# A change to a kernel

A Trainium2 kernel in raw Bass. Each change is traced through the code before it is run; then its result is given, and at the end why.

## The inputs

From the reference program:

~~~python
D_MODEL = 2048
BATCH = 1
SEQ = 256
DEPTH = 1
MIX_WIDTH = D_MODEL
ATTN_WIDTH = MIX_WIDTH // 2
LRU_WIDTH = MIX_WIDTH - ATTN_WIDTH
HEAD_DIM = 64
N_Q_HEADS = ATTN_WIDTH // HEAD_DIM
N_KV_HEADS = 4
Q_PER_KV = N_Q_HEADS // N_KV_HEADS
WINDOW = 128
BLOCK = 128
ROPE_THETA = 10000.0
LRU_BLOCK = 64
N_LRU_BLOCKS = LRU_WIDTH // LRU_BLOCK
CONV_WIDTH = 4
CONV_PAD_LEFT = 2
CONV_PAD_RIGHT = CONV_WIDTH - 1 - CONV_PAD_LEFT
LRU_C = 8.0
PEER_HEADS = 8
PEER_QDIM = 256
PEER_HALF = PEER_QDIM // 2
N_KEYS = 128
N_EXPERTS = N_KEYS * N_KEYS
PEER_TOPK = 16
PEER_CHUNK = 128
EPS = 1e-6
NEG = -1e30
Q_COLS = N_Q_HEADS * HEAD_DIM
KV_COLS = N_KV_HEADS * HEAD_DIM
IN_COLS = Q_COLS + 2 * KV_COLS + 2 * LRU_WIDTH
MLA_HEADS = 8
Q_LORA = 512
KV_LORA = 512
QK_NOPE = 128
QK_ROPE = 64
V_DIM = 128
Q_BLOCK = 128
DIL_HEADS = 8
DIL_DIM = 128
DIL_PATTERNS = ((128, 1), (512, 4), (2048, 16))
DIL_BLOCK = 64
N_BRANCH = 2
D_FF = -(-8 * D_MODEL // (3 * 256)) * 256
RMS_EPS = 1e-6
def setup_inputs(seed=0):
    out = dict(first_inputs(seed))
    for name, value in second_inputs(seed + 1).items():
        if name != "x":
            out[name + "_2"] = value
    return out
def setup_inputs(seed=0):
    import zlib
    import numpy as np
    out = dict(_drawn_inputs(seed))
    spreads = {}
    factors = {'sink': 8.0,
     'fwd_ba': 8.0,
     'fwd_bx': 8.0,
     'bwd_ba': 8.0,
     'bwd_bx': 8.0,
     'g_attn_out': 4.418,
     'g_lru_out': 5.018,
     'g_ffn': 8.0,
     'g_mix_2': 2.932,
     'b_gate_2': 8.0,
     'g_cq_2': 8.0,
     'g_ckv_2': 6.142,
     'g_q_nope_2': 8.0,
     'g_q_rope_2': 8.0,
     'g_k_nope_2': 8.0,
     'g_k_rope_2': 8.0,
     'g_q_dil_2': 8.0,
     'g_k_dil_2': 8.0,
     'g_ffn_2': 5.591}
    for name, (base, spread) in spreads.items():
        noise = np.random.default_rng([zlib.crc32(name.encode()), seed]).standard_normal(out[name].shape)
        drawn = base * np.exp(spread * noise) if base else spread * noise
        out[name] = __import__('jax').numpy.asarray(drawn.astype(out[name].dtype))
    for name, factor in factors.items():
        out[name] = (out[name] * factor).astype(out[name].dtype)
    return out
~~~

## The kernel

This version passes the check below. Parts that the changes do not touch are left out, as marked.

~~~python
from contextlib import ExitStack
import math
import numpy as np
import concourse.bass as bass
from concourse import mybir
F32 = mybir.dt.float32
F32R = mybir.dt.float32r
U32 = mybir.dt.uint32
ALU = mybir.AluOpType
ACT = mybir.ActivationFunctionType
AX = mybir.AxisListType
P = 128
S = 256
NB = S // P
D = 2048
KT = D // P
# ... lines 17 to 24 left out
PH = 8
TOPK = 16
NE = PH * TOPK
# ... lines 28 to 40 left out
ROWS = [("sink", NQ), ("g_q_nope_2", NOPE), ("g_q_rope_2", ROPE), ("g_k_nope_2", NOPE),
        ("g_k_rope_2", ROPE), ("g_q_dil_2", 128), ("g_k_dil_2", 128), ("iota", N_KEYS)]
def offsets(table):
    at, out = 0, {}
# ... lines 45 to 50 left out
class Engine:
# ... lines 52 to 54 left out
    def wait(self, *marks):
        for m in marks:
            if m is None:
                continue
            if isinstance(m, list):
# ... lines 60 to 62 left out
            if self.met.get(sem.name, 0) < value:
                self.met[sem.name] = value
                self.steps.append(lambda e, sem=sem, value=value: e.wait_ge(sem, value))
    def do(self, fn, *after):
        self.wait(*after)
        if self.chained and self.count:
            self.wait((self.sem, self.count))
        self.count += 1
        self.steps.append(lambda e: fn(e).then_inc(self.sem, 1))
        return (self.sem, self.count)
    def quiet(self, fn, *after):
        self.wait(*after)
        self.steps.append(fn)
    def mark(self):
        return (self.sem, self.count)
    def dma(self, out, in_, counter, *after):
        self.wait(*after)
        counter[1] += 16
        self.steps.append(lambda e: e.dma_start(out, in_).then_inc(counter[0], 16))
# ... lines 82 to 85 left out
class Side:
    def __init__(self):
        self.live = []
    def add(self, stage, rate=1, delay=0):
        self.live.append([stage, rate, delay])
    def step(self):
        for entry in list(self.live):
# ... lines 93 to 100 left out
        for _ in main:
            self.step()
    def finish(self):
        while self.live:
            self.step()
class Ready(list):
    def __init__(self):
        self.groups = {}
    def put(self, group, mark):
        self.append(mark)
        self.groups.setdefault(group, []).append(mark)
    def of(self, tile):
        return self.groups[tile // 4]
def build(nc, A, G_dram, out):
    ctx = ExitStack()
    with ctx:
# ... lines 117 to 119 left out
        act, dve, pool = (Engine(sem(n), chained=True) for n in ("act_done", "dve_done", "pool_done"))
        base = (nc.sbuf_base + 63) // 64 * 64
        used = {}
        def at(name, offset, shape, dt=F32):
            size = 4 * int(np.prod(shape[1:]))
            used[name] = (offset, offset + size)
            assert base + offset + size <= nc.sbuf_usable_end, (name, offset, size)
            return nc.alloc_sbuf_tensor_at(name, shape, dt, offset=base + offset)
        KB = 1024
# ... lines 129 to 137 left out
        WR = HHL + 32 * KB
        PH0 = WR + 64 * KB
# ... lines 140 to 154 left out
        def columns(n):
            a = small_at[0]
            small_at[0] += n
            assert small_at[0] <= 640, small_at
            return small[:, a:a + n]
# ... lines 160 to 162 left out
        def take(kind, n=None):
# ... lines 164 to 168 left out
            assert False, "all banks are held"
        def pe_wait_bank(i):
            assert bank_free[i] is not None
# ... lines 172 to 179 left out
        class Weights:
# ... lines 181 to 195 left out
            def split(self):
# ... lines 197 to 199 left out
                while self.n_load <= i:
# ... lines 201 to 205 left out
                b = dve.do(lambda e: e.tensor_tensor(lo, raw, hi.bitcast(F32), ALU.subtract),
# ... lines 207 to 210 left out
            def next(self):
                i = self.n_used
                self.n_used += 1
                while self.n_split < min(i + N_SPLIT, len(self.chunks)):
# ... lines 215 to 223 left out
        def gemm_rows(ws, a_hi, a_lo, ready, tiles, n_out, consume, width=BANK):
            per = WCH // width
            for n in range(n_out):
# ... lines 227 to 230 left out
                while c0 < tiles:
# ... lines 232 to 234 left out
                    for b in range(NB):
                        for k in range(k_here):
# ... lines 237 to 239 left out
                            cut = slice(k * width, (k + 1) * width)
                            tok = slice(b * P, (b + 1) * P)
# ... lines 242 to 252 left out
                    yield
        def gemm_cols(ws, a_hi, a_lo, ready, tiles, n_out, consume):
            per = WCH // (P * tiles)
            for n in range(n_out):
# ... lines 257 to 261 left out
                for t in range(tiles):
                    pe.wait(ready.of(t))
                    cut = slice(((n % per) * tiles + t) * P, ((n % per) * tiles + t + 1) * P)
# ... lines 265 to 273 left out
                yield
        def power_mean(ss, n, width, *after):
            v, half, r = columns(n), columns(n), columns(n)
            m = dve.do(lambda e: e.tensor_scalar(v, ss, 1.0 / width, EPS, ALU.mult, ALU.add), *after)
            k = pool.do(lambda e: e.memset(half, -0.5))
            return r, pool.do(lambda e: e.tensor_tensor(r, v, half, ALU.pow), m, k)
        def norm_rows(src, dst, gain, width, *after, blocks=range(NB)):
            marks = []
            for b in blocks:
                ss = columns(1)
                m = act.do(lambda e, b=b, ss=ss: e.activation(dst(b), src(b), ACT.Square, accum_out=ss), *after)
                r, m = power_mean(ss, 1, width, m)
                marks.append(dve.do(lambda e, b=b, r=r: e.scalar_tensor_tensor(
                    out=dst(b), in0=src(b), scalar=r, in1=gain, op0=ALU.mult, op1=ALU.mult), m))
            return marks
        QUARTERS = [slice(q * BANK, (q + 1) * BANK) for q in range(D // BANK)]
        def square_of(b, q, sums, *after):
            cut = QUARTERS[q]
            return act.do(lambda e: e.activation(xn[:, b, cut], x[:, b, cut], ACT.Square,
                                                 accum_out=sums[:, q:q + 1]), *after)
        def norm_to_columns(sums, squared, gain_in, out_marks, hi, lo, *after, free=None):
            scale = {}
            for b in range(NB):
                ss = columns(1)
                m = dve.do(lambda e, ss=ss, b=b: e.tensor_reduce(ss, sums[b], AX.X, ALU.add), squared[b])
                scale[b] = power_mean(ss, 1, D, m)
            return rows_to_columns(scale, [gain_in, *after], out_marks, hi, lo, free=free)
        def rows_to_columns(scale, after, out_marks, hi, lo, before=None, free=None):
            rows_of = [{}, {}]
            def make_rows(q):
                cut = QUARTERS[q]
                for b in range(NB):
                    r, m = scale[b]
                    m = [m, before(b, q) if before else None]
                    rows_of[b][q] = dve.do(lambda e, b=b, r=r: e.scalar_tensor_tensor(
                        out=xn[:, b, cut], in0=x[:, b, cut], scalar=r, in1=g_row[:, cut],
                        op0=ALU.mult, op1=ALU.mult), m, after)
# ... lines 311 to 319 left out
        def flip_steps(out_marks, src, hi, lo, tiles, marks, free=None, plain=None, blocks=range(NB), kind="side",
                       first=0, last=None):
            for t0 in range(first, tiles if last is None else last, 4):
                for b in blocks:
# ... lines 324 to 332 left out
                    tok = slice(b * P, (b + 1) * P)
                    if plain is not None:
# ... lines 335 to 338 left out
                        yield
# ... lines 340 to 342 left out
                    d = dve.do(lambda e, got=got, t0=t0, n=n, tok=tok: e.tensor_tensor(
                        lo[:, t0:t0 + n, tok], got, hi[:, t0:t0 + n, tok].bitcast(F32), ALU.subtract), a)
                    bank_free[i] = [a, d]
                    out_marks.put(t0 // 4, d)
                    yield
        def attention(score, bias, sink, value, dv, dst, sbuf_s, sbuf_pt, state, ready):
            pe.wait(ready)
            halves = []
            for pair in range(2):
# ... lines 352 to 356 left out
                halves.append((i, m))
            got = []
            for pair, (i, m) in enumerate(halves):
                d = bias(sbuf_s, pair, psum[i], m, state["s_free"])
                bank_free[i] = [d]
                got.append(d)
            top, neg, tot, rec = columns(4), columns(4), columns(4), columns(4)
            m = dve.do(lambda e: e.tensor_reduce(top, sbuf_s[:], AX.X, ALU.max), got)
            if sink is not None:
                top2 = columns(4)
# ... lines 367 to 369 left out
            m = dve.do(lambda e: e.tensor_scalar(neg, top2, -1.0, None, ALU.mult), m)
            if sink is not None:
                away, ex, tot2 = columns(4), columns(4), columns(4)
                m = dve.do(lambda e: e.tensor_tensor(away, sink, neg, ALU.add), m)
            yield
            es = None
            for j in range(4):
                es = act.do(lambda e, j=j: e.activation(sbuf_s[:, j, :], sbuf_s[:, j, :], ACT.Exp,
                                                        bias=neg[:, j:j + 1], accum_out=tot[:, j:j + 1]), m)
            if sink is not None:
                es2 = act.do(lambda e: e.activation(ex, away, ACT.Exp), m)
            yield
            copies = []
            for pair in range(2):
# ... lines 384 to 397 left out
                copies.append(c)
            state["s_free"] = [m]
            yield
            if sink is not None:
                inv = dve.do(lambda e: e.tensor_tensor(tot2, tot, ex, ALU.add), es2, es)
            else:
                tot2, inv = tot, es
            inv = dve.do(lambda e: e.reciprocal(rec, tot2), inv)
# ... lines 406 to 415 left out
            d = dve.do(lambda e: e.tensor_tensor(dst, o_ps, rec.unsqueeze(2).broadcast_to([P, 4, dv]), ALU.mult),
                       m, inv, state.get("out_free"))
            bank_free[i] = [d]
            state["out"].append(d)
            yield
        def rope_rows(src, dst, heads, b, tmp, ready, bank_mark=None):
            cos = rope_t[:, b, 0, :].unsqueeze(1).broadcast_to([P, heads, 64])
            sin = rope_t[:, b, 1, :].unsqueeze(1).broadcast_to([P, heads, 64])
            t0, t1 = tmp
            a = dve.do(lambda e: e.tensor_tensor(t0, src, cos, ALU.mult), ready)
            dve.do(lambda e: e.tensor_tensor(t1[:, :, 0:32], src[:, :, 32:64], sin[:, :, 0:32], ALU.mult), ready)
            c = dve.do(lambda e: e.tensor_tensor(t1[:, :, 32:64], src[:, :, 0:32], sin[:, :, 32:64], ALU.mult))
            return c, dve.do(lambda e: e.tensor_tensor(dst, t0, t1, ALU.add), a, c)
        o = PH0
# ... lines 430 to 470 left out
        for _ in range(N_RAW):
# ... lines 472 to 476 left out
        first_sums, h_ready = [columns(1) for _ in range(NB)], Ready()
        m0 = act.do(lambda e: e.activation(xn[:, 0, :], x[:, 0, :], ACT.Square, accum_out=first_sums[0]), x_in[0])
        m1 = dve.do(lambda e: e.tensor_tensor_reduce(
            out=xn[:, 1, :], in0=x[:, 1, :], in1=x[:, 1, :], scale=1.0, scalar=0.0,
            op0=ALU.mult, op1=ALU.add, accum_out=first_sums[1]), x_in[1])
        norm_to_columns(first_sums, [m0, m1], [gain, ident_in], h_ready, h_hi, h_lo)
        act.wait(consts_in)
        dve.wait(consts_in)
        side = Side()
        rec_marks = []
        def take_rec(n, ps, m):
# ... lines 488 to 490 left out
            m = act.do(lambda e: e.activation(c, ps, ACT.Identity, bias=col("conv_b", n), scale=tap(2)), m)
            for w, out_at, in_at in ((0, slice(2, S), slice(0, S - 2)), (1, slice(1, S), slice(0, S - 1)),
                                     (3, slice(0, S - 1), slice(1, S))):
                m = dve.do(lambda e, w=w, o_=out_at, i_=in_at: e.scalar_tensor_tensor(
                    out=c[:, o_], in0=ps[:, i_], scalar=tap(w), in1=c[:, o_], op0=ALU.mult, op1=ALU.add), m)
            rec_marks.append(m)
# ... lines 497 to 499 left out
        def softplus(d):
# ... lines 501 to 503 left out
            m = act.do(lambda e: e.activation(t[0], t[0], ACT.Exp, scale=-1.0), m)
            m = dve.do(lambda e: e.tensor_scalar(t[0], t[0], 1.0, None, ALU.add), m)
            m = act.do(lambda e: e.activation(t[0], t[0], ACT.Ln), m)
            n = dve.do(lambda e: e.tensor_scalar(t[1], lam, -1.0, 0.0, ALU.mult, ALU.max), consts_in)
            m = dve.do(lambda e: e.tensor_tensor(t[1], t[1], t[0], ALU.add), m, n)
            k = dve.do(lambda e: e.tensor_scalar(t[2], t[1], 8.0, None, ALU.mult), m)
            m = dve.do(lambda e: e.tensor_scalar(t[3], t[1], -8.0, None, ALU.mult), m)
            return t[2], t[3], [k, m]
        def recurrence():
# ... lines 513 to 531 left out
            def gates_of_tile(k, free):
# ... lines 533 to 535 left out
                act.do(lambda e: e.activation(R[:, k % 4, :], psum[i][:, 0:S], ACT.Sigmoid, bias=col(ba, n)), m, free)
                a = act.do(lambda e: e.activation(I[:, k % 4, :], psum[i][:, S:2 * S], ACT.Sigmoid, bias=col(bx, n)), m)
# ... lines 538 to 544 left out
            yield
            free = h_ready
            for r, (d, part) in enumerate(rounds):
# ... lines 548 to 553 left out
                yield
# ... lines 555 to 559 left out
                for k in range(4):
                    m_a = act.do(lambda e, k=k, s=s_neg[:, t0 + k:t0 + k + 1]: e.activation(
                        R[:, k, :], R[:, k, :], ACT.Exp, scale=s), m_t)
                yield
                m = dve.do(lambda e: e.tensor_scalar(Q, T, 1.0, None, ALU.add), m_t, free)
                m = dve.do(lambda e: e.reciprocal(Q, Q), m)
                m_q = dve.do(lambda e: e.tensor_tensor(T, T, Q, ALU.mult), m)
                m_c = pool.do(lambda e, t0=t0: e.tensor_tensor(I, I, c_cols[:, t0:t0 + LT // 2, :], ALU.mult), m_i)
                yield
                m_s = act.do(lambda e: e.activation(T, T, ACT.Sqrt, scale=2.0), m_q)
                yield
                m = dve.do(lambda e: e.tensor_tensor(I, I, T, ALU.mult), m_c, m_s)
                for k in range(4):
                    if d == 0:
                        f = dve.do(lambda e, k=k, t0=t0: e.tensor_tensor_scan(
                            h_sum[:, t0 + k, :], R[:, k, :], I[:, k, :], 0.0, ALU.mult, ALU.add), m, m_a)
                    else:
                        f = dve.do(lambda e, k=k: e.tensor_tensor_scan(
                            Q[:, k, ::-1], R[:, k, ::-1], I[:, k, ::-1], 0.0, ALU.mult, ALU.add), m, m_a)
# ... lines 579 to 582 left out
                lru_done.append(f)
# ... lines 584 to 586 left out
                yield
        qkv_marks = {"q": [[], []], "k": [[], []], "v": []}
        def take_qkv(n, b, ps, m):
            n = n - 1
            if n >= 0:
# ... lines 592 to 594 left out
                qkv_marks["q"][b].append(r)
# ... lines 596 to 599 left out
            qkv_marks["k"][b].append(r2)
            v = act.do(lambda e: e.activation(v_rows[:, b, :, :].rearrange("p h d -> p (h d)"), ps[:, 256:512],
                                              ACT.Copy), m)
            qkv_marks["v"].append(v)
# ... lines 604 to 606 left out
        def attention_1(b):
            for g in range(NKV):
                att[b]["out_free"] = list(q_ready.of(2 * g))
                def score(j, ps, g=g):
                    hh = 4 * g + j
                    at_p = slice(HD * (hh % 2), HD * (hh % 2) + HD)
                    return lambda e: e.matmul(ps, q_cols[at_p, hh // 2, b * P:(b + 1) * P],
                                              k_cols[at_p, g, :], start=True, stop=True)
                def bias(sb, pair, ps, m, free):
                    mask = window[:, (1 - b) * P:(1 - b) * P + S].unsqueeze(1).broadcast_to([P, 2, S])
                    return dve.do(lambda e: e.scalar_tensor_tensor(
                        out=sb[:, pair::2, :], in0=ps[:].rearrange("p (j s) -> p j s", j=2),
                        scalar=HD ** -0.5, in1=mask, op0=ALU.mult, op1=ALU.add), m, free, win_in)
                yield from attention(
                    score, bias, row("sink")[:, 4 * g:4 * g + 4],
# ... lines 622 to 624 left out
        def take_gate(n, ps, m):
            m = act.do(lambda e: e.activation(gate_c[:, n, :], ps, ACT.Copy), m, rope_gone)
            gate_marks.append(m)
            return [m]
        gate_marks = []
        side.add(recurrence(), delay=4)
# ... lines 631 to 634 left out
        def flip_q(part):
            marks = [[qkv_marks["q"][b][part]] for b in range(NB)]
            yield from flip_steps(q_ready, lambda b, t: q_rows[:, b, t * P:(t + 1) * P], None, None, NQ // 2,
                                  marks, plain=q_cols, first=4 * part, last=4 * part + 4)
        step = 0
        for _ in gemm_rows(ws, h_hi, h_lo, h_ready, KT, 3, take_qkv):
# ... lines 641 to 645 left out
            if step == 11:
                side.add(attention_1(0))
                side.add(attention_1(1), delay=2)
            side.step()
        rope_gone = [dve.mark()]
        side.add(flip_q(1), delay=1)
        side.beside(gemm_cols(ws, h_hi, h_lo, h_ready, KT, LT, take_gate))
        h_free = [pe.mark()]
        while len(lru_done) < 4:
# ... lines 655 to 658 left out
        m = dve.do(lambda e: e.tensor_tensor(ylru[:], gate_c[:], h_sum[:], ALU.mult), lru_done, m)
        m2 = act.do(lambda e: e.activation(h_sum[:], ylru[:], ACT.Square), m)
# ... lines 661 to 665 left out
        pe.wait(m2, k)
# ... lines 667 to 669 left out
        m = dve.do(lambda e, i=i: e.tensor_scalar(rs_bc[:], psum[i][:, 0:S], 1.0 / LW, EPS, ALU.mult, ALU.add), m3, k)
        bank_free[i] = [m]
        m = act.do(lambda e: e.activation(rs_bc[:], rs_bc[:], ACT.Sqrt), m)
        m = dve.do(lambda e: e.reciprocal(rs_bc[:], rs_bc[:]), m)
        side.step()
        ylru_ready = Ready()
        for t4 in (0, 4):
            for t in range(t4, t4 + 4):
                m1 = dve.do(lambda e, t=t: e.scalar_tensor_tensor(
                    out=ylru[:, t, :], in0=ylru[:, t, :], scalar=col("g_lru_out", t), in1=rs_bc[:],
                    op0=ALU.mult, op1=ALU.mult), m, m2)
            part, to = slice(t4, t4 + 4), slice(T0 + t4, T0 + t4 + 4)
            a = act.do(lambda e, part=part, to=to: e.activation(h_hi[:, to, :], ylru[:, part, :], ACT.Copy), m1, h_free)
            d = dve.do(lambda e, part=part, to=to: e.tensor_tensor(
                h_lo[:, to, :], ylru[:, part, :], h_hi[:, to, :].bitcast(F32), ALU.subtract), a, h_free)
# ... lines 685 to 687 left out
        def add_and_square(sums, squared, *after):
            def consume(n, b, ps, m):
                m = add_to_x(n, b, ps, m)
                squared[b].append(square_of(b, n, sums[b], m, *after))
                return m
            return consume
        g_att = at("g_att", o + 36 * KB, [P, AW])
        y_rows = at("y_rows", SCR, [P, NB, AW])
        g_att_in = sp.dma(g_att[:], A["g_attn_out"], gain_sem, lru_done)
        y_ready = Ready()
        def finish_attention():
            while len(att[0]["out"]) < NKV or len(att[1]["out"]) < NKV:
                yield
            marks = norm_rows(lambda b: q_rows[:, b, :], lambda b: y_rows[:, b, :], g_att[:], AW,
                              att[0]["out"], att[1]["out"], g_att_in, lru_done)
            yield
            yield from flip_steps(y_ready, lambda b, t: y_rows[:, b, t * P:(t + 1) * P], h_hi, h_lo, T0, marks,
                                  free=h_free)
        side.add(finish_attention(), rate=2)
        side.beside(gemm_rows(ws, h_hi[:, T0:KT, :], h_lo[:, T0:KT, :], ylru_ready, LT, D // BANK, add_to_x))
        side.finish()
        gone = [dve.mark(), act.mark(), pe.mark(), pool.mark()]
        gain = load_gain("g_ffn", gone)
        sums, squared = [columns(4) for _ in range(NB)], [[], []]
        for _ in gemm_rows(ws, h_hi, h_lo, y_ready, T0, D // BANK, add_and_square(sums, squared, gone)):
            pass
        h_free = [pe.mark()]
        f_ready = Ready()
        xn_rows = norm_to_columns(sums, squared, gain, f_ready, h_hi, h_lo, free=h_free)
        gone = [gone, h_free]
        acts_free = [gone, gone]
        hid_e = [at("hid_e_hi", PH0, [P, PT, S], F32R), at("hid_e_lo", PH0 + 16 * KB, [P, PT, S], F32R)]
        acts = [at(f"acts{i}", PH0 + (32 + 16 * i) * KB, [P, PT, S]) for i in range(2)]
        g_part = at("g_part", SCR, [P, S, PT])
        o = PH0
        sub_k = at("sub_k", o, [P, 2 * PH, N_KEYS])
        scores1 = at("scores1", o + 8 * KB, [P, 2 * PH, N_KEYS])
        scores0 = at("scores0", o + 16 * KB, [P, 2, N_KEYS])
        qp = [at(f"qp{i}", o + 17 * KB + KB * i, [P, S]) for i in range(2)]
        o += 19 * KB
# ... lines 728 to 737 stand in the diff
        hot1 = [at(f"hot1_{i}", PH0 + 512 * i, [P, N_KEYS]) for i in range(N_HOT)]
        hot2 = [at(f"hot2_{i}", SCR + 16 * KB + 512 * i, [P, N_KEYS]) for i in range(N_HOT)]
        stage = [at(f"g_stage{i}", SCR + 8 * KB * i, [P, PARTS, PT, PT]) for i in range(2)]
        subk_sem = [sem("sub_k_in"), 0]
        subk_in = sp.dma(sub_k[:], A["sub_k"], subk_sem, gone)
        score_marks = {}
        def top16(values, src, indices, after):
            m = dve.do(lambda e: e.max(values[:, 0:8], src), after)
            m = dve.do(lambda e: e.max_index(indices[:, 0:8], values[:, 0:8], src), m)
            m = dve.do(lambda e: e.match_replace(src, values[:, 0:8], src, -3e38), m)
            m = dve.do(lambda e: e.max(values[:, 8:16], src), m)
            return dve.do(lambda e: e.max_index(indices[:, 8:16], values[:, 8:16], src), m)
        def route_half(b, n):
            src = scores0[:, n % 2, :] if b == 0 else scores1[:, n, :]
            return top16(val[:, b, n, :], src, idx[:, b, n, :], [score_marks[n], gone])
        def route_head(b, h):
# ... lines 754 to 780 stand in the diff
        def take_pq(n, ps, m):
            q_in[n] = act.do(lambda e: e.activation(qp[n % 2][:], ps, ACT.Copy), m, qp_free[n % 2])
            return [q_in[n]]
        def score_half(n):
            q, i = qp[n % 2], take("side")
            pe_wait_bank(i)
            pe.wait(q_in[n], subk_in)
            for b in range(NB):
                fn = lambda e, b=b: e.matmul(psum[i][:, b * P:(b + 1) * P], q[:, b * P:(b + 1) * P],
                                             sub_k[:, n, :], start=True, stop=True)
                k = pe.do(fn) if b else pe.quiet(fn)
            qp_free[n % 2] = [k]
            act.do(lambda e: e.activation(scores0[:, n % 2, :], psum[i][:, 0:P], ACT.Copy), k, gone,
                   routed0.get(n - 2))
            c = act.do(lambda e: e.activation(scores1[:, n, :], psum[i][:, P:2 * P], ACT.Copy), k, gone)
            bank_free[i] = [c]
            score_marks[n] = c
# ... lines 798 to 805 stand in the diff
            if n > 1:
                route_0(n - 2)
        score_half(2 * PH - 1)
        route_0(2 * PH - 2)
        route_0(2 * PH - 1)
        scored = pe.mark()
        g_out_sem = [[sem(f"g_out{i}"), 0] for i in range(2)]
        xn_gone, turned = f_ready, {}
        stage_free = [[xn_gone], [xn_gone]]
        g_written, hot_free = [], [[xn_rows, scored] for _ in hot1]
        def turn_choices(b):
            i = take("side")
            pe_wait_bank(i)
            pe.wait(picked_of[b])
            for k in range(3):
                fn = lambda e, k=k: e.transpose(psum[i][:, k * P:(k + 1) * P], picked[:, b, k, :], ident[:])
                m = pe.do(fn) if k == 2 else pe.quiet(fn)
            turned[b] = act.do(lambda e: e.activation(
                by_choice[:, :, b * P:(b + 1) * P], psum[i][:, 0:3 * P].rearrange("p (k q) -> p k q", q=P),
                ACT.Copy), m, scored, list(routed0.values()))
            bank_free[i] = [turned[b]]
        def build_g(b):
            turn_choices(b)
            yield
            iota, hots = row("iota"), {}
            def make_hots(t):
                h = t % N_HOT
                m1 = dve.do(lambda e: e.tensor_scalar(
                    hot1[h][:], iota, by_choice[:, 0, t:t + 1], by_choice[:, 2, t:t + 1],
                    ALU.is_equal, ALU.mult), turned[b], hot_free[h])
                m2 = pool.do(lambda e: e.tensor_scalar(
                    hot2[h][:], iota, by_choice[:, 1, t:t + 1], None, ALU.is_equal), turned[b], hot_free[h])
                hots[t] = [m1, m2]
            def product(t4):
                i, s, at_t = take("side"), t4 // PT % 2, t4 % PT
                pe_wait_bank(i)
                pe.wait(hots[t4 + 3])
                for k in range(4):
                    h = (t4 + k) % N_HOT
                    fn = lambda e, h=h, k=k: e.matmul(
                        psum[i][:, k * P:(k + 1) * P], hot2[h][:], hot1[h][:], start=True, stop=True)
                    m = pe.do(fn) if k == 3 else pe.quiet(fn)
                for k in range(4):
                    hot_free[(t4 + k) % N_HOT] = [m]
                a = act.do(lambda e: e.activation(
                    stage[s][:, :, at_t:at_t + 4, :].rearrange("p a t j -> p t a j"),
                    psum[i][:].rearrange("p (t a j) -> p t a j", t=4, a=PARTS), ACT.Copy), m, stage_free[s])
                bank_free[i] = [a]
                if at_t + 4 == PT:
                    t0 = t4 + 4 - PT
                    w = sp.dma(G_dram[:, :, t0:t0 + PT, :].rearrange("a p t j -> p a t j"), stage[s][:],
                               g_out_sem[s], a)
                    stage_free[s] = [w]
                    g_written.append(w)
            for step in range(P // 8 + 1):
                t = b * P + 8 * step
                if step:
                    product(t - 8)
                    product(t - 4)
                if step < P // 8:
# ... lines 866 to 879 stand in the diff
            return sp.dma(g_part[:].rearrange("p t j -> p (t j)"),
                          G_dram[p].rearrange("p t j -> p (t j)"), g_in_sem, *after)
        def gate_steps(p, g_in, dst, free):
            a_p = acts[p % 2]
            for g in range(PT // 4):
                t4 = slice(4 * g, 4 * g + 4)
                m = dve.do(lambda e, t4=t4: e.tensor_tensor(
                    a_p[:, t4, :], a_p[:, t4, :], g_part[:, :, t4].rearrange("p t j -> p j t"), ALU.mult),
                    g_in, acts_done[p % 2])
                a = act.do(lambda e, t4=t4: e.activation(dst[0][:, t4, :], a_p[:, t4, :], ACT.Copy), m, free)
                d = dve.do(lambda e, t4=t4: e.tensor_tensor(
                    dst[1][:, t4, :], a_p[:, t4, :], dst[0][:, t4, :].bitcast(F32), ALU.subtract), a, free)
                gated[p].put(g, d)
                g_read[p] = m
                acts_free[p % 2] = [a, d]
                yield
        gated, g_read = {p: Ready() for p in range(PARTS)}, {}
        def u_products(p, gating):
            def take_u(n, ps, m):
                m = act.do(lambda e: e.activation(acts[p % 2][:, n, :], ps, ACT.Gelu_apprx_tanh), m,
                           acts_free[p % 2])
                acts_done[p % 2].append(m)
                return [m]
            next(gating, None)
            acts_done[p % 2] = []
            for n, _ in enumerate(gemm_cols(ws, h_hi, h_lo, f_ready, KT, PT, take_u)):
# ... lines 906 to 913 stand in the diff
        g_in = load_g(0, g_written)
        routing_gone = [pe.mark(), act.mark(), dve.mark(), pool.mark()]
        gf_row = at("gf_row", PH0 + 32 * KB, [P, D])
        junk = at("junk", PH0 + 40 * KB, [P, BANK])
        gf_sem = [sem("g_final_in"), 0]
        gain_next = load_gain("g_mix_2", routing_gone)
        sx, sy = [columns(4) for _ in range(NB)], [columns(4) for _ in range(NB)]
        squared = [[], []]
        def take_v(n, b, ps, m):
            return add_to_x(n, b, ps, m)
        def take_last_v(n, b, ps, m):
            cut = QUARTERS[n]
            added = add_to_x(n, b, ps, m)
            m = square_of(b, n, sx[b], added, g_read[PARTS - 1])
            m = dve.do(lambda e: e.tensor_tensor(x[:, b, cut], x[:, b, cut], gf_row[:, cut], ALU.mult), m, gf_in)
            squared[b].append(act.do(lambda e: e.activation(junk[:], x[:, b, cut], ACT.Square,
                                                            accum_out=sy[b][:, n:n + 1]), m, junk_free))
            return added
        hid_of = [hid_e] * PARTS
        hid_of[PARTS - 2] = [h_hi, h_lo]
        hid_free = routing_gone
        gating = gate_steps(0, g_in, hid_of[0], hid_free)
        for p in range(PARTS):
            if p + 2 < PARTS:
                u_products(p + 2, gating)
                for _ in gating:
                    pass
            u_end, v_before = pe.mark(), hid_free
            if p + 1 < PARTS:
                g_in = load_g(p + 1, g_read[p])
            if p + 3 == PARTS:
                side.add(gate_steps(p + 1, g_in, hid_of[p + 1], u_end))
            elif p + 2 == PARTS:
                side.add(gate_steps(p + 1, g_in, hid_of[p + 1], v_before))
                junk_free = acts_free[0]
                gf_in = sp.dma(gf_row[:], A["g_final"], gf_sem, junk_free)
            side.beside(gemm_rows(ws, *hid_of[p], gated[p], PT, D // BANK, take_last_v if p + 1 == PARTS else take_v))
            side.finish()
            hid_free = [pe.mark()]
# ... lines 953 to 956 left out
        for b in range(NB):
            tx, ty, ty_r = columns(1), columns(1), columns(1)
            m = dve.do(lambda e, b=b, tx=tx: e.tensor_reduce(tx, sx[b], AX.X, ALU.add), squared[b])
            r, m1 = power_mean(tx, 1, D, m)
            r1.append((r, m1))
            m = dve.do(lambda e, b=b, ty=ty: e.tensor_reduce(ty, sy[b], AX.X, ALU.add), squared[b])
            m = dve.do(lambda e, ty=ty, ty_r=ty_r, r=r: e.scalar_tensor_tensor(
                out=ty_r, in0=ty, scalar=r, in1=r, op0=ALU.mult, op1=ALU.mult), m, m1)
# ... lines 965 to 969 left out
        rows_to_columns(scale, gain_next, h_ready, h_hi, h_lo, before=renew_x, free=[pe.mark()])
# ... lines 971 to 975 left out
        PA = PH0
# ... lines 977 to 992 left out
        def head_norm(src, heads, width, gain_name, dst, ready):
            n = heads * width
            ss = columns(heads)
# ... lines 996 to 998 left out
            m = dve.do(lambda e: e.tensor_reduce(ss, sq, AX.X, ALU.add), a)
            c = dve.do(lambda e: e.tensor_tensor(nt, src, row(gain_name).unsqueeze(1).broadcast_to(
                [P, heads, width]), ALU.mult), a, consts_in)
            r, m = power_mean(ss, heads, width, m)
            d = dve.do(lambda e: e.tensor_tensor(dst, nt, r.unsqueeze(2).broadcast_to([P, heads, width]),
                                                 ALU.mult), m, c)
# ... lines 1005 to 1007 left out
        def take_lat(n, b, ps, m):
            ss = columns(1)
            a = act.do(lambda e: e.activation(sq_tmp[:], ps, ACT.Square, accum_out=ss), m, tmp_free[0])
            r, k = power_mean(ss, 1, QL, a)
            d = dve.do(lambda e: e.scalar_tensor_tensor(
                out=lat_rows[:, b, n, :], in0=ps, scalar=r, in1=g_lat[:, n * QL:(n + 1) * QL],
                op0=ALU.mult, op1=ALU.mult), k, lat_gain)
            lat_marks[b].append(d)
            return [a, d]
        lat_gain = sp.dma(g_lat[:], A["g_lat"], gain_sem, everything)
        for _ in gemm_rows(ws, h_hi, h_lo, h_ready, KT, 2, take_lat):
            pass
        kr_marks = [[], []]
        def take_kr(n, b, ps, m):
# ... lines 1022 to 1026 left out
            kr_marks[b].append(r)
            return [c]
        for _ in gemm_rows(ws, h_hi, h_lo, h_ready, KT, 1, take_kr, width=ROPE):
            pass
        dil_marks = {"q": [[], []], "k": [[], []], "v": []}
        def take_dv(n, b, ps, m):
            d = act.do(lambda e: e.activation(dv_rows[:, b, 4 * n:4 * n + 4, :].rearrange("p h w -> p (h w)"),
                                              ps, ACT.Copy), m, everything)
            dil_marks["v"].append(d)
# ... lines 1036 to 1039 left out
        side.add(flip_steps(kr_ready, lambda b, t: kr_rows[:, b, :, :].rearrange("p a d -> p (a d)"), None, None, 1,
                            kr_marks, free=everything, plain=kr_cols[:].unsqueeze(1)))
# ... lines 1042 to 1044 left out
        def take_uq(n, b, ps, m):
            if n < 2:
                c, d = head_norm(ps.rearrange("p (h w) -> p h w", h=4), 4, NOPE, "g_q_nope_2",
                                 q2_rows[:, b, 4 * n:4 * n + 4, :], m)
                mla_marks["qn"][b].append(d)
# ... lines 1050 to 1052 left out
            mla_marks["qr"][b].append(r)
            return [c]
        for _ in gemm_rows(ws, lat_hi[:, 0:QLT, :], lat_lo[:, 0:QLT, :], lat_ready, QLT, 3, take_uq):
            pass
        def take_ukv(n, b, ps, m):
            if n < 2:
                c, d = head_norm(ps.rearrange("p (h w) -> p h w", h=4), 4, NOPE, "g_k_nope_2",
                                 kn_rows[:, b, 4 * n:4 * n + 4, :], m)
                mla_marks["kn"][b].append(d)
# ... lines 1062 to 1064 left out
            mla_marks["v"].append(d)
# ... lines 1066 to 1069 left out
        for _ in gemm_rows(ws, lat_hi[:, QLT:2 * QLT, :], lat_lo[:, QLT:2 * QLT, :], lat_ready_kv, QLT, 4, take_ukv):
            pass
# ... lines 1072 to 1075 left out
        def mla_flips():
            yield from flip_steps(q2_flipped, lambda b, t: q2_rows[:, b, t, :], None, None, H2, mla_marks["qn"],
                                  free=lat_gone, plain=qn_cols)
            yield from flip_steps(kn_flipped, lambda b, t: kn_rows[:, b, t, :], None, None, H2, mla_marks["kn"],
                                  free=lat_gone, plain=kn_cols)
            yield from flip_steps(mla_ready, lambda b, t: qr_rows[:, b, 2 * t:2 * t + 2, :].rearrange(
# ... lines 1082 to 1084 left out
            side.add(attention_mla(1), delay=2)
# ... lines 1086 to 1091 left out
        def attention_mla(b):
            scale = (NOPE + ROPE) ** -0.5
            for g in range(H2 // 4):
                def score(j, ps, g=g):
                    hh = 4 * g + j
                    at_p = slice(ROPE * (hh % 2), ROPE * (hh % 2) + ROPE)
                    tok = slice(b * P, (b + 1) * P)
# ... lines 1099 to 1101 left out
                def bias(sb, pair, ps, m, free):
                    return dve.do(lambda e: e.tensor_scalar(
                        sb[:, pair::2, :], ps[:].rearrange("p (j s) -> p j s", j=2),
                        scale, None, ALU.mult), m, free)
                yield from attention(score, bias, None,
                                     lambda j, kb, g=g: v2_rows[:, kb, 4 * g + j, :], VD,
                                     o2_rows[:, b, 4 * g:4 * g + 4, :], s2_buf[b], pt2_buf[b], mla[b], mla_ready)
        def take_dil(n, b, ps, m):
# ... lines 1110 to 1112 left out
            assert len(flipped) == 4
            c, d = head_norm(ps.rearrange("p (h w) -> p h w", h=4), 4, 128, ("g_q_dil_2", "g_k_dil_2")[which],
                             dst, [m, flipped])
            dil_marks["qk"[which]][b].append(d)
            return [c]
        side.add(mla_flips(), rate=2)
# ... lines 1119 to 1127 left out
        for _ in flip_steps(dil_ready, lambda b, t: dq_rows[:, b, t, :], None, None, H2, dil_marks["q"],
                            free=mla_gone, plain=dq_cols):
            pass
# ... lines 1131 to 1135 left out
        def dil_flips():
            yield from flip_steps(dil_ready, lambda b, t: dk_rows[:, b, t, :], None, None, H2, dil_marks["k"],
                                  free=mla_gone, plain=dk_cols)
            yield from flip_steps(om_ready, lambda b, t: o2_rows[:, b, t, :], om_hi, om_lo, H2,
# ... lines 1140 to 1142 left out
            side.add(attention_dil(1), delay=2)
        def attention_dil(b):
            for g in range(H2 // 4):
# ... lines 1146 to 1149 left out
                def bias(sb, pair, ps, m, free, g=g):
                    cut = slice((1 - b) * P, (1 - b) * P + S)
                    for j in (pair, pair + 2):
                        slope = 2.0 ** (-8.0 * (4 * g + j + 1) / H2)
                        k = dve.do(lambda e, j=j, slope=slope: e.scalar_tensor_tensor(
                            out=sb[:, j, :], in0=dist[:, 0, cut], scalar=-slope, in1=dist[:, 1, cut],
                            op0=ALU.mult, op1=ALU.add), free, dist_in)
                    return dve.do(lambda e: e.scalar_tensor_tensor(
                        out=sb[:, pair::2, :], in0=ps[:].rearrange("p (j s) -> p j s", j=2),
                        scalar=128 ** -0.5, in1=sb[:, pair::2, :], op0=ALU.mult, op1=ALU.add), m, k)
                yield from attention(score, bias, None,
                                     lambda j, kb, g=g: dv_rows[:, kb, 4 * g + j, :], 128,
                                     o2_rows[:, b, 4 * g:4 * g + 4, :], s2_buf[b], pt2_buf[b], dil[b], dil_ready)
        def take_g0(n, ps, m):
            if n == H2:
                assert len(dil_ready) >= 8
            m = act.do(lambda e: e.activation(g_cols[:, n, :], ps, ACT.Identity, bias=col("b_gate_2", n)),
                       m, list(dil_ready))
            g0_marks.append(m)
            return [m]
        def take_ya(n, ps, m):
            m = dve.do(lambda e: e.tensor_tensor(g_cols[:, n, :], ps, g_cols[:, n, :], ALU.mult), m, g0_sig)
# ... lines 1172 to 1174 left out
        side.add(dil_flips(), rate=2)
        side.beside(gemm_cols(ws, h_hi, h_lo, h_ready, KT, KT, take_g0))
        g0_sig.append(act.do(lambda e: e.activation(g_cols[:], g_cols[:], ACT.Sigmoid), g0_marks))
# ... lines 1178 to 1187 left out
        def take_g1(n, ps, m):
            g1_marks.append(act.do(lambda e: e.activation(g1_cols[:, n, :], ps, ACT.Sigmoid,
                                                          bias=col("b_gate_2", KT + n)), m, att_gone, dil_read))
            return [g1_marks[n]]
        def take_yb(n, ps, m):
            m = dve.do(lambda e: e.tensor_tensor(g1_cols[:, n, :], ps, g1_cols[:, n, :], ALU.mult), m, g1_marks[n])
# ... lines 1194 to 1196 left out
            z_ready.put(n // 4, dve.do(lambda e: e.tensor_tensor(
                h_lo[:, n, :], g_cols[:, n, :], h_hi[:, n, :].bitcast(F32), ALU.subtract), a, h_free))
# ... lines 1199 to 1203 left out
        for _ in gemm_cols(ws, od_hi, od_lo, od_ready, H2, KT, take_yb):
            pass
        gone = [act.mark(), dve.mark(), pe.mark()]
        gain = load_gain("g_ffn_2", gone)
        sums, squared = [columns(4) for _ in range(NB)], [[], []]
        for _ in gemm_rows(ws, h_hi, h_lo, z_ready, KT, D // BANK, add_and_square(sums, squared, gone)):
            pass
# ... lines 1211 to 1221 left out
        for part, tiles in enumerate(FF_PARTS):
            hid_ready, silu_marks = Ready(), {}
            def take_gu(n, ps, m):
# ... lines 1225 to 1228 left out
                d = dve.do(lambda e: e.tensor_tensor(g_tmp[s][:], ps, g_tmp[s][:], ALU.mult), m, silu_marks[i])
                a = act.do(lambda e: e.activation(hid_hi[:, i, :], g_tmp[s][:], ACT.Copy), d, hid_free)
                k = dve.do(lambda e: e.tensor_tensor(hid_lo[:, i, :], g_tmp[s][:], hid_hi[:, i, :].bitcast(F32),
                                                     ALU.subtract), a, hid_free)
# ... lines 1233 to 1235 left out
            for _ in gemm_cols(ws, h_hi, h_lo, f_ready, KT, 2 * tiles, take_gu):
                pass
            def to_x(n, b, ps, m):
                cut = slice(n * BANK, (n + 1) * BANK)
# ... lines 1240 to 1243 left out
            for _ in gemm_rows(ws, hid_hi, hid_lo, hid_ready, tiles, D // BANK, to_x):
                pass
# ... lines 1246 to 1278 left out
def layout(i):
# ... lines 1280 to 1286 left out
    row = {n: i[n][0] for n, _ in ROWS if n != "iota"}
    row["iota"] = np.arange(N_KEYS, dtype=f)
    c["rows"] = np.ascontiguousarray(np.broadcast_to(np.concatenate([row[n] for n, _ in ROWS]), (P, N_ROWS)))
    def every_partition(v):
        return np.ascontiguousarray(np.broadcast_to(v, (P, D)))
# ... lines 1292 to 1294 left out
    c["g_attn_out"] = np.ascontiguousarray(np.broadcast_to(i["g_attn_out"][0], (P, AW)))
    c["g_lat"] = np.ascontiguousarray(np.broadcast_to(
        np.concatenate([i["g_cq_2"][0], i["g_ckv_2"][0]]), (P, 2 * QL)))
    pos = np.arange(S, dtype=f)[:, None]
    def table(inv):
        ang = pos * inv[None, :]
# ... lines 1301 to 1324 left out
    c["sub_k"] = np.ascontiguousarray(sk.reshape(2 * PH, N_KEYS, P).transpose(2, 0, 1))
# ... lines 1326 to 1349 left out
def kernel(**inputs):
    import concourse.bacc as bacc
    from concourse.bass_utils import run_bass_kernel_spmd
# ... lines 1353 to 1357 left out
~~~

## The check

Each version is built for the chip and then run in the instruction-level simulator with its race detector on. The run must end, and the outputs must be finite and agree with the reference within bounds. A version can fail by a data race, a semaphore race, a deadlock, NaN or inf, wrong values, a read of memory that it has not written, or a refusal by the build. The simulator fills memory that was never written with NaN and refuses most reads of bytes that still belong to an earlier tile.

## Change 1, to the kernel above

~~~diff
--- before.py
+++ after.py
@@ -728,10 +728,10 @@
         val = at("val", o, [P, NB, 2 * PH, TOPK])
         idx = at("idx", o + 2 * KB, [P, NB, 2 * PH, TOPK], U32)
         cand = at("cand", o + 4 * KB, [P, TOPK, TOPK])
-        eq = at("eq", o + 5 * KB, [P, TOPK, TOPK])
+        eq = at("eq", PH0 + 48 * KB, [P, PH, TOPK, TOPK])
         best = at("best", o + 6 * KB, [P, NB, PH, TOPK])
         pos = at("pos", o + 7 * KB, [P, NB, PH, TOPK], U32)
-        half_u = [at(f"half_u{i}", o + 8 * KB + 64 * i, [P, TOPK], U32) for i in range(2)]
+        half_u = [at(f"half_u{i}", o + (8 - 3 * i) * KB, [P, PH, TOPK], U32) for i in range(2)]
         picked = at("picked", o + 9 * KB, [P, NB, 3, NE])
         by_choice = at("by_choice", PH0 + 16 * KB, [P, 3, S])
         N_HOT = 16
@@ -754,27 +754,40 @@
             m = dve.do(lambda e: e.tensor_tensor(
                 cand[:], val[:, b, 2 * h, :].unsqueeze(2).broadcast_to([P, TOPK, TOPK]),
                 val[:, b, 2 * h + 1, :].unsqueeze(1).broadcast_to([P, TOPK, TOPK]), ALU.add))
-            m = top16(best[:, b, h, :], cand[:].rearrange("p a b -> p (a b)"), pos[:, b, h, :], [m])
-            yield
-            mine = slice(h * TOPK, (h + 1) * TOPK)
-            g = picked[:, b, 2, mine]
-            tot, rec, neg = columns(1), columns(1), columns(1)
-            k = dve.do(lambda e: e.tensor_scalar(neg, best[:, b, h, 0:1], -1.0, None, ALU.mult), m)
-            k = act.do(lambda e: e.activation(g, best[:, b, h, :], ACT.Exp, bias=neg, accum_out=tot), k)
-            m1 = dve.do(lambda e: e.tensor_scalar(half_u[0][:], pos[:, b, h, :], 4, None, ALU.logical_shift_right), m)
-            m2 = dve.do(lambda e: e.tensor_scalar(half_u[1][:], pos[:, b, h, :], 15, None, ALU.bitwise_and), m)
+            best_of[b].append(top16(best[:, b, h, :], cand[:].rearrange("p a b -> p (a b)"), pos[:, b, h, :], [m]))
+        def pick_choices(b):
+            g = picked[:, b, 2, :].rearrange("p (h k) -> p h k", h=PH)
+            tot, rec = columns(PH), columns(PH)
+            m0 = best_of[b]
+            k = dve.do(lambda e: e.tensor_tensor(
+                g, best[:, b, :, :], best[:, b, :, 0:1].broadcast_to([P, PH, TOPK]), ALU.subtract), m0)
+            k = act.do(lambda e: e.activation(g, g, ACT.Exp), k)
+            m1 = dve.do(lambda e: e.tensor_scalar(half_u[0][:], pos[:, b, :, :], 4, None, ALU.logical_shift_right))
+            m2 = dve.do(lambda e: e.tensor_scalar(half_u[1][:], pos[:, b, :, :], 15, None, ALU.bitwise_and))
             yield
             iota = row("iota")[:, 0:TOPK].unsqueeze(1).broadcast_to([P, TOPK, TOPK])
             for i in range(2):
-                m = dve.do(lambda e, i=i: e.tensor_tensor(
-                    eq[:], half_u[i][:].unsqueeze(2).broadcast_to([P, TOPK, TOPK]), iota, ALU.is_equal), m, m1, m2)
-                m = dve.do(lambda e, i=i: e.tensor_tensor(
-                    eq[:], eq[:], idx[:, b, 2 * h + i:2 * h + i + 1, :].broadcast_to([P, TOPK, TOPK]), ALU.mult), m)
-                m = dve.do(lambda e, i=i: e.tensor_reduce(picked[:, b, i, mine], eq[:], AX.X, ALU.add), m)
+                for h in range(PH):
+                    m = dve.do(lambda e, i=i, h=h: e.tensor_tensor(
+                        eq[:, h, :, :], half_u[i][:, h, :].unsqueeze(2).broadcast_to([P, TOPK, TOPK]), iota,
+                        ALU.is_equal), m1, m2)
+                    if h % 4 == 3:
+                        yield
+                for h in range(PH):
+                    m = dve.do(lambda e, i=i, h=h: e.tensor_tensor(
+                        eq[:, h, :, :], eq[:, h, :, :],
+                        idx[:, b, 2 * h + i:2 * h + i + 1, :].broadcast_to([P, TOPK, TOPK]), ALU.mult))
+                    if h % 4 == 3:
+                        yield
+                m = dve.do(lambda e, i=i: e.tensor_reduce(
+                    picked[:, b, i, :].rearrange("p (h k) -> p h k", h=PH), eq[:], AX.X, ALU.add))
                 yield
-            m = dve.do(lambda e: e.reciprocal(rec, tot), k)
-            picked_of[b].append(dve.do(lambda e: e.tensor_scalar(g, g, rec, None, ALU.mult), m))
+            m = dve.do(lambda e: e.tensor_reduce(tot, g, AX.X, ALU.add), k)
+            m = dve.do(lambda e: e.reciprocal(rec, tot))
+            picked_of[b].append(dve.do(lambda e: e.tensor_tensor(
+                g, g, rec.unsqueeze(2).broadcast_to([P, PH, TOPK]), ALU.mult)))
             yield
+        best_of = [[], []]
         picked_of = [[], []]
         qp_free = [[gone], [gone]]
         q_in, routed0 = {}, {}
@@ -798,8 +811,7 @@
         def route_0(n):
             routed0[n] = route_half(0, n)
             if n % 2:
-                for _ in route_head(0, n // 2):
-                    pass
+                route_head(0, n // 2)
         for n, _ in enumerate(gemm_cols(ws, h_hi, h_lo, f_ready, KT, 2 * PH, take_pq)):
             if n > 0:
                 score_half(n - 1)
@@ -866,14 +878,18 @@
                     for k in range(8):
                         make_hots(t + k)
                 yield
-        def route_block_1():
+        def choices():
+            yield from pick_choices(0)
+            side.add(build_g(0), delay=1)
             for h in range(PH):
                 for n in (2 * h, 2 * h + 1):
                     route_half(1, n)
                     yield
-                yield from route_head(1, h)
-            side.add(build_g(1))
-        ROUTE_RATE = 4
+                route_head(1, h)
+                yield
+            yield from pick_choices(1)
+            side.add(build_g(1), delay=1)
+        ROUTE_RATE = 3
         g_in_sem = [sem("g_in"), 0]
         acts_done = [[], []]
         def load_g(p, *after):
@@ -906,8 +922,7 @@
                 side.step()
                 if n % 4 == 3:
                     next(gating, None)
-        side.add(build_g(0))
-        side.add(route_block_1(), rate=ROUTE_RATE)
+        side.add(choices(), rate=ROUTE_RATE)
         for p in range(2):
             u_products(p, iter(()))
         side.finish()
~~~

### Trace

1. The diff, hunk by hunk.
 - Buffers: `eq` grows to [P, 8, 16, 16] (8 KiB) at PH0+48 KiB. `half_u` grows to [P, 8, 16] (512 B each), at o+8 KiB and o+5 KiB.
 - `route_head` stops after `top16` and appends to `best_of[b]`. A new generator `pick_choices(b)` does softmax and index lookup for eight heads into `picked`.
 - `route_0` calls `route_head` plainly.
 - `route_block_1` becomes `choices()`, which adds `build_g(0)` and later `build_g(1)`, each with `delay=1`. `ROUTE_RATE` goes 4 to 3.
 - The side list starts with `choices()` alone instead of `build_g(0)` plus the routing. These builds touch `hot1`, `hot2`, `stage`, `by_choice` and side PSUM banks.

2. Space near `o` = PH0+19 KiB: `val` 0-2, `idx` 2-4, `cand` 4-5, `half_u1` 5-5.5, `best` 6-7, `pos` 7-8, `half_u0` 8-8.5, `picked` 9-12 (KiB from o). Nothing overlaps. `columns` use falls from 3 per head over 16 heads (48) to 16 per block over 2 blocks (32), so the 640 limit is safe.

3. First writes and operands in `pick_choices`. `best` and `pos` for block b come from `top16` on DVE, and `dve` is chained, so each DVE step waits for the previous one. Exp waits for the subtract mark `k`. The `tot` reduce waits for the Exp mark. Reciprocal and product follow in the chain. All operands are in SBUF, and the broadcasts have matching shapes [P, 8, 16] or [P, 16, 16]. Subtracting the first of the sorted values is the same maximum as before. `picked_of[b]` gets the last DVE mark, which covers both index reduces. `best_of` is bound before the first `route_0` call. These points close.

4. Is the memory at PH0+48 KiB free for `eq`? It is `acts[1]`, at PH0+48 to 64 KiB. DVE has already waited on `gone` through `route_half`, so earlier users are covered. The later user is the GELU write of `u_products(1)`, which, ACT's own chain apart, waits only on `acts_free[1]`, that is `gone`, and on its matmul. Is the last read of `eq` issued before it?

5. Count of yields in `choices`. `pick_choices`: 1, then 2 × (2+2+1) = 10, then 1, so 12. The routing of block 1: 8 × (2+1) = 24. The second `pick_choices`: 12. Total 48. With PT = 16 (16 KiB per `acts` buffer), `u_products(0)` gives 16 side steps of 3 advances, 48. So every `eq` access is issued before p=1.
 Issue is not completion. The last `eq` reduce is in side step 16, while the first GELU of p=1 orders itself after DVE only through a weight split. `while self.n_split < min(i + N_SPLIT, ...)` splits ahead, so with N_SPLIT above 1 that split precedes the reduce. The value of N_SPLIT is left out. This is a possible race, not a settled one.

6. How do the two builds now lie in time? `choices` is advanced three times per side step. The 13th advance, in side step 5, adds `build_g(0)`. `step` iterates `list(self.live)`, so the entry is first seen in step 6. The lines that apply the delay are left out; reading `delay=1` as one skipped step, `turn_choices(0)` is in step 7. Loop trip 0 is in step 8 and trip 16 (the last products) in step 24.
 The 49th advance, in side step 17, adds `build_g(1)` with the same delay: `turn_choices(1)` in step 19 and trip 0 in step 20. The gap of 12 steps does not depend on how the delay is counted, since both have `delay=1`. `build_g(0)` still has trips 12 to 16 to do.

7. Was such an overlap possible before? Old routing had 7 yields per head, 56 in all, at 4 per step: `build_g(1)` was added in step 15, with trip 0 in step 17. `build_g(0)` started in step 1, with trip 15 in step 17. There it first issued the products of 112-119 (slots 0-7), made 120-127 (slots 8-15), and then block 1 made 128-135 in slots 0-7, already given a new `hot_free`. In step 18 block 0 consumed slots 8-15 before block 1 refilled them. The old overlap of two trips was harmless because block 0 made no more hots.

8. The new overlap, by hand. `h = t % N_HOT`, N_HOT = 16.
 - Step 19: block 0, trip 11, issues `product(80)` and `product(84)`, which set `hot_free[0..7]`, and makes hots 88-95 in slots 8-15.
 - Step 20: block 0, trip 12, issues products 88 and 92 and makes hots 96-103 in slots 0-7. Then block 1, trip 0, makes hots 128-135: 128 % 16 = 0, so slots 0-7 again.
 - The wait of that write is `turned[b], hot_free[h]`. `hot_free[0..7]` still holds the PE marks of products 80 and 84, because products 96 and 100 are not yet issued.
 - Step 21: `product(96)` does `pe.wait(hots[t4 + 3])`, which is `hots[99]`, and reads `hot1[0..3]` and `hot2[0..3]`.

9. Does anything order the write for t=128 against the read by `product(96)`? Through `hot_free[0]` the DVE write waits for PE only up to the product of t=80. The PE read waits for DVE and Pool only up to the marks for t=99, which precede the writes for t=128. `turned[1]` is an ACT mark behind a step 19 transpose, earlier than `product(96)` in PE's queue. Chaining on `dve` and `pool` orders those engines with themselves only. The overview page of the Trainium skill says that the engines run in parallel and synchronise only through semaphores. The read and the write are therefore unordered, on DVE for `hot1` and on Pool for `hot2`.

10. Would a different delay reading avoid it? With an odd trip offset, block 1 would hold slots 0-7 unconsumed while block 0, which runs first in the next step, refills those slots. Sixteen slots cannot serve two builds that each leave 8 outstanding and refill the other 8. Only an overlap at block 0's last two trips is safe, and the gap of 12 is too short for that.

11. `stage` suffers too. Block 0 at t=96-111 has `96 // 16 % 2` = 0, and block 1 at t=128-143 also has stage 0. Both write its first half before either DMA has set a new `stage_free[0]`. G would be wrong even if timing were benign. No wait in this cycle depends on a later increment, so a hang is not indicated.

12. Weighing. The hot-slot conflict follows from printed counts and holds on every schedule as a missing order. It is met during the p=1 products. The `eq` against `acts[1]` conflict may come slightly earlier and is of the same class. Wrong values would follow, but the race detector should report the unordered access first. The forecast is a data race.

Verdict before the run: it fails with a data race (chance of passing: 4 in 100).

### Result

The version failed with a data race.

~~~text
RaceCondition: Single-core race (core 0)
WRITE(acts1_96) without proper synchronization with prior op READ(eq_106) which is DVE instruction #726, but this WRITE is only synchronized with DVE instructions through #720.
Prior Instruction I-7874 : DVE TensorReduce wait:S[dve_done]>=724 out=[dt.float32@picked_111_set+512:[[768, 128], [1, 128]]] in=[dt.float32@eq_106_set:[[2048, 128], [16, 128], [1, 16]]] op=AluOpType.add axis=AxisListType.X  update:S[dve_done]++1
Current Instruction I-2948 : ACT Activation wait:S[act_done]>=346 out=[dt.float32@acts1_96_set:[[4096, 128], [1, 256]]] in=[dt.float32@bank2_set:[[512, 128], [1, 256]], 0, 1, 0] func=ActivationFunctionType.Gelu_apprx_tanh  update:S[act_done]++1
~~~

## Trying a fix

Steps 4 and 5 found it: READ(eq_106), #726, is block 1's last index reduce (picked+512), and WRITE(acts1_96), the GELU, is synchronized only through #720. `acts_free[1]` needs that reduce's mark. Steps 8 to 11 name the second slip, overlapping builds; `build_g(1)` must follow `build_g(0)`.

~~~diff
--- before.py
+++ after.py
@@ -782,4 +782,5 @@
                 m = dve.do(lambda e, i=i: e.tensor_reduce(
                     picked[:, b, i, :].rearrange("p (h k) -> p h k", h=PH), eq[:], AX.X, ALU.add))
+                acts_free[1] = [gone, m]
                 yield
             m = dve.do(lambda e: e.tensor_reduce(tot, g, AX.X, ALU.add), k)
@@ -889,4 +890,6 @@
                 yield
             yield from pick_choices(1)
+            while len(g_written) < P // PT:
+                yield
             side.add(build_g(1), delay=1)
         ROUTE_RATE = 3
~~~

The last reduce is issued in side step 16, before p=1, so its GELUs read the new `acts_free[1]` and wait for it. Block 0 makes 128 / 16 = 8 entries in `g_written`; only then is `build_g(1)` added, when every hot slot and stage has its final free mark. `side.finish()` drains the longer tail before `load_g(0, g_written)`. The waits point backwards, so a deadlock is unlikely. The left-out stepping lines and a fault in the batched access patterns remain the risks. Chance of passing: 87 in 100.

The patched version passed the check.

The run confirms that both hunks together pass; neither was run alone, and the patched version was not run on a chip. The patch cures the fault: the GELU of p=1 now waits for the mark of the last reduce. It gives up the overlap of the two builds. The count of 8 entries rests on PT = 16, which is left out but fits the 8 KiB of each `g_stage` buffer; the loop itself is written with `P // PT`. Setting `acts_free[1]` to `[gone, dve.mark()]` just before `u_products(1)` should also order that GELU, since the last reduce is issued by then; that was not run.

## Why change 1 failed

The rule that decides is the overview page's: engines synchronise only through semaphores, so issue order between ACT and DVE orders nothing. Before the change `eq` lay at `o + 5 * KB`, outside `acts[1]`, and the early `gone` was enough for the GELU.

The fault could show on hardware: GELU could overwrite `eq` before DVE reads it, giving wrong expert indices. Not run on a chip.

The trace in hindsight. The forecast was right, and the reported pair is the one found in steps 4 and 5; step 12, though, rested the verdict chiefly on the hot-slot conflict. Recounting confirms 48 advances, step 16, trip 12 in step 20, and slots 0-7 for both t=96 and t=128. One claim is too narrow: step 5 says that the GELU is ordered after DVE "only through a weight split", but `product` also makes PE wait for DVE marks through `hots[t4 + 3]`. Those in side step 16 are for hots made one step earlier, before the reduce, so the conclusion stands. Step 5's "a possible race, not a settled one" is settled by the message as a race. The step numbers of the turns and trips in steps 6 and 8 rest on an assumed `delay`, though the gap of 12 does not, as step 6 says. Step 9's "unordered" rests on PE waits in left-out lines, so "holds on every schedule" in step 12 was not shown. The hot-slot and `stage` faults were not run to; the patched version lacks both, since `build_g(1)` is added only once block 0 has issued the DMA of its last stage, so block 1 waits for block 0's final free marks.

To carry over. When scratch moves onto a buffer that another engine fills later, compare what that writer waits for, directly or through other engines, with the mark of the scratch's last access; being issued earlier is not enough. When two generators share a ring of slots, recount how far they overlap.
